# A change to a kernel

A Trainium2 kernel in Tile for eight cores. Each change is traced through the code before it is run; then its result is given, and at the end why.

## The inputs

From the reference program:

~~~python
D_MODEL = 1024
BATCH = 1
SEQ = 256
DEPTH = 2
GRID_W = 64
CTX_LEN = 256
N_MOD = 9
D_FF = 2816
N_BRANCH = 4
BRANCH_WIDTH = D_MODEL // 2
GLA_HEADS = 4
GLA_DV = BRANCH_WIDTH // GLA_HEADS
GLA_DK = GLA_DV // 2
GLA_RANK = 16
GLA_NORMALIZER = 16.0
GLA_CHUNK = 64
SGU_GROUPS = 4
SGU_GC = BRANCH_WIDTH // SGU_GROUPS
SGU_CHUNK = 128
FNET_GROUPS = 4
FNET_GC = BRANCH_WIDTH // FNET_GROUPS
CONV_TAPS = 3
EPS = 1e-6
IN_SIZES = (GLA_HEADS * GLA_DK, GLA_HEADS * GLA_DK, BRANCH_WIDTH, BRANCH_WIDTH, 2 * GLA_RANK,
            BRANCH_WIDTH, BRANCH_WIDTH, BRANCH_WIDTH, BRANCH_WIDTH, BRANCH_WIDTH, BRANCH_WIDTH)
COL_Q = GLA_HEADS * GLA_DK
COL_K = 2 * GLA_HEADS * GLA_DK
COL_V = COL_K + BRANCH_WIDTH
COL_R = COL_V + BRANCH_WIDTH
COL_A = COL_R + 2 * GLA_RANK
IN_WIDTH = COL_A + 6 * BRANCH_WIDTH
kernel_name = 'hybrid_gla_sgu_fnet_conv_dit_block'
_drawn_inputs = setup_float32
def setup_float32(seed: int = 0) -> dict:
    key = jax.random.key(0)
    ks = jax.random.split(key, 22)
    def nrm(k, shape, scale):
        return scale * jax.random.normal(k, shape, jnp.float32)
    return {
        'x': nrm(ks[0], (BATCH, SEQ, D_MODEL), 1.0),
        'c': nrm(ks[1], (BATCH, D_MODEL), 1.0),
        'ctx': nrm(ks[2], (BATCH, CTX_LEN, D_MODEL), 1.0),
        'c_ctx': nrm(ks[3], (D_MODEL,), 1.0),
        'w_ada': nrm(ks[4], (DEPTH, D_MODEL, N_MOD * D_MODEL), 0.5 * D_MODEL ** -0.5),
        'b_ada': nrm(ks[5], (DEPTH, N_MOD * D_MODEL), 0.02),
        'g_norm': 1.0 + nrm(ks[6], (DEPTH, 3, D_MODEL), 0.05),
        'w_ff1': nrm(ks[7], (DEPTH, 2, D_MODEL, D_FF), D_MODEL ** -0.5),
        'w_ff3': nrm(ks[8], (DEPTH, 2, D_MODEL, D_FF), D_MODEL ** -0.5),
        'w_ff2': nrm(ks[9], (DEPTH, 2, D_FF, D_MODEL), D_FF ** -0.5),
        'w_in': nrm(ks[10], (DEPTH, D_MODEL, IN_WIDTH), D_MODEL ** -0.5),
        'w_gla_a2': nrm(ks[11], (DEPTH, 2, GLA_RANK, GLA_HEADS * GLA_DK), GLA_RANK ** -0.5),
        'b_gla_a2': 2.0 + nrm(ks[12], (DEPTH, 2, GLA_HEADS * GLA_DK), 0.1),
        'g_gla_norm': 1.0 + nrm(ks[13], (DEPTH, GLA_HEADS, GLA_DV), 0.05),
        'w_sgu': nrm(ks[14], (DEPTH, SGU_GROUPS, SGU_CHUNK, SGU_CHUNK), 0.5 * SGU_CHUNK ** -0.5),
        'b_sgu': 1.0 + nrm(ks[15], (DEPTH, SGU_GROUPS, SGU_CHUNK), 0.1),
        'w_conv': nrm(ks[16], (DEPTH, CONV_TAPS, BRANCH_WIDTH), CONV_TAPS ** -0.5),
        'w_branch': nrm(ks[17], (DEPTH, N_BRANCH, BRANCH_WIDTH, D_MODEL), BRANCH_WIDTH ** -0.5),
        'w_gate': nrm(ks[18], (DEPTH, N_BRANCH, D_MODEL, D_MODEL), D_MODEL ** -0.5),
        'b_gate': nrm(ks[19], (DEPTH, N_BRANCH, D_MODEL), 0.02),
        'w_out': nrm(ks[20], (DEPTH, D_MODEL, D_MODEL), D_MODEL ** -0.5),
        'g_final': 1.0 + nrm(ks[21], (D_MODEL,), 0.05),
    }
def setup_float32(seed=0):
    import zlib
    import numpy as np
    out = dict(_drawn_inputs(seed))
    spreads = {}
    factors = {'b_gla_a2': 53.184, 'g_gla_norm': 7.203, 'b_gate': 8.0, 'w_gla_a2': 8.0, 'b_sgu': 2.702}
    for name, (base, spread) in spreads.items():
        noise = np.random.default_rng([zlib.crc32(name.encode()), seed]).standard_normal(out[name].shape)
        drawn = base * np.exp(spread * noise) if base else spread * noise
        out[name] = jnp.asarray(drawn.astype(out[name].dtype))
    for name, factor in factors.items():
        out[name] = (out[name] * factor).astype(out[name].dtype)
    return out
def setup_inputs():
    return {k: jnp.asarray(v).astype(jnp.bfloat16) for k, v in setup_float32(0).items()}
~~~

## The kernel

This version passes the check below. Parts that the changes do not touch are left out, as marked.

~~~python
import numpy as np
import ml_dtypes
import concourse.bass as bass
from concourse import mybir
BF = mybir.dt.bfloat16
F32 = mybir.dt.float32
ACT = mybir.ActivationFunctionType
ALU = mybir.AluOpType
GROUPS = [list(range(8))]
EPS = 1e-6
LEVELS = (64, 32, 16, 8, 4, 2, 1)
def input_shard_spec():
    eight = ("core_a", "core_b", "hbm")
    return {
        "x": (None, eight, None),
        "ctx": (None, eight, None),
        "w_ff1": (None, None, None, eight),
        "w_ff3": (None, None, None, eight),
        "w_ff2": (None, None, eight, None),
    }
def _constants():
    P = 128
    t = np.arange(P)
    S, T = t[:, None], t[None, :]
    mf, mb, masks_f, masks_b = [], [], [], []
    for h in LEVELS:
        base = T // (2 * h) * (2 * h)
        mid = base + h
        query = T >= mid
        mf.append(np.where(query, (S >= mid) & (S <= T), (S > T) & (S < mid)))
        mb.append(np.where(~query, (S >= T) & (S < mid), (S >= mid) & (S < T)))
        same = (S // (2 * h)) == (T // (2 * h))
        masks_f.append(same & (S < mid) & (T >= mid))
        masks_b.append(same & (S >= mid) & (T < mid))
    mf.append(S <= T)
    mb.append(S >= T)
    eye = np.eye(P)
    masks = masks_f + [2.0 * eye] + masks_b
    c = np.arange(P)
    ang = 2 * np.pi * np.outer(c, c) / P
    cs = np.concatenate([np.cos(ang), np.sin(ang)], axis=1)
    parts = dict(
        ident=eye,
        onesd=np.full((P, P), 1.0 / 1024),
        onesv=np.full((P, P), 1.0 / 128),
        ones=np.ones((P, P)),
        mkf=S > T,
        mkb=S < T,
        cs=cs,
        mf=np.concatenate(mf, axis=1),
        mb=np.concatenate(mb, axis=1),
        masks=np.concatenate(masks, axis=1),
    )
    offs, cols, o = {}, [], 0
    for k, v in parts.items():
        v = np.asarray(v, np.float32)
        offs[k] = (o, o + v.shape[1])
        o += v.shape[1]
        cols.append(v)
    table = np.concatenate(cols, axis=1).astype(ml_dtypes.bfloat16)
    cl = []
    for half in range(2):
        own = half * 128 + t
        other = (1 - half) * 128 + t
        sc = 1.0 / np.sqrt(256.0 * 128.0)
        blocks = []
        for f, sg in ((np.cos, 1.0), (np.sin, -1.0)):
            for src in (own, other):
                blocks.append(sg * sc * f(2 * np.pi * np.outer(src, own) / 256))
        cl.append(np.concatenate(blocks, axis=1))
    cl = np.stack(cl).astype(ml_dtypes.bfloat16)
    vec = np.zeros((2, P, 6), np.float32)
    fwd = (t < 64).astype(np.float32)
    for half in range(2):
        w = np.where(fwd > 0, half, 1 - half)
        vec[half, :, 0] = w
        vec[half, :, 1] = 1 - w
        vec[half, :, 2] = half
        vec[half, :, 3] = 1 - half
        vec[half, :, 4] = 1 - fwd
        vec[half, :, 5] = fwd
    return offs, table, cl, vec
class Plan:
    def __init__(self):
        self.clk = dict(pe=0.0, act=0.0, dve=0.0, pool=0.0)
        self.fin, self.acc, self.tags = {}, {}, {}
        self.coll = {}
        self.loads = []
        self.last = 0.0
    def alloc(self, t, tag, bufs):
        ring = self.tags.setdefault(tag, [])
        n = t.tensor.name
        self.fin[n] = self.acc[n] = 0.0
        if len(ring) >= bufs:
            old = min(ring, key=lambda o: self.acc[o])
            ring.remove(old)
            self.fin[n] = self.acc[n] = self.acc[old] + 0.15
        ring.append(n)
    def when(self, *aps):
        return max([self.fin.get(a.tensor.name, 0.0) for a in aps], default=0.0)
    def op(self, e, cost, outs, ins):
        t = max(self.clk[e], self.when(*outs) - 0.05 if e != "pe" else 0.0, self.when(*ins))
        for o in outs:
            t = max(t, self.fin.get(o.tensor.name, 0.0) if o.tensor.name not in self.wrote else 0.0)
        end = t + cost
        self.clk[e] = end
        vis = end + (0.2 if e == "pe" else 0.14)
        for o in outs:
            self.wrote.add(o.tensor.name)
            self.fin[o.tensor.name] = max(self.fin.get(o.tensor.name, 0.0), vis)
        for a in (*outs, *ins):
            self.acc[a.tensor.name] = max(self.acc.get(a.tensor.name, 0.0), vis)
        self.last = max(self.last, vis)
    wrote = set()
    def exchange(self, dst, src, stream, nbytes):
        t = max(self.when(src) + 0.45, self.coll.get(stream, 0.0) + 0.8)
        end = t + nbytes / 360e3 + 1.0
        self.coll[stream] = end
        self.acc[src.tensor.name] = max(self.acc.get(src.tensor.name, 0.0), end - 0.5)
        self.fin[dst.tensor.name] = self.acc[dst.tensor.name] = end
        self.last = max(self.last, end)
    def load(self, dst, nbytes, depth):
        t = max(self.loads[-1] if self.loads else 0.0, self.loads[-depth] + 2.0 if len(self.loads) >= depth else 0.0)
        end = max(t, self.when(dst) - 2.0) + nbytes / 330e3
        self.loads.append(end)
        self.fin[dst.tensor.name] = end + 2.2
class Modelled:
    def __init__(self, eng, name, plan):
        self.eng, self.name, self.plan = eng, name, plan
    def __getattr__(self, f):
        fn = getattr(self.eng, f)
        def call(*a, **k):
            aps = [v for v in (*a, *k.values()) if hasattr(v, "tensor")]
            outs = [aps[0]] + ([k["accum_out"]] if "accum_out" in k else [])
            ins = [v for v in aps if not any(v is o for o in outs)]
            n = aps[0].free_size()
            if self.name == "pe":
                cost = max(0.027, n * 0.00047 * (4 if aps[1].dtype == F32 else 1))
            elif self.name == "act":
                cost = 0.05 + n * 0.00096
            else:
                cost = 0.065 + n * 0.00104
            self.plan.op(self.name, cost, outs, ins)
            return fn(*a, **k)
        return call
class Tiles:
    def __init__(self, pool, plan, bufs):
        self.pool, self.plan, self.bufs = pool, plan, bufs
    def tile(self, shape, dtype, **k):
        t = self.pool.tile(shape, dtype, **k)
        self.plan.alloc(t, (id(self), k.get("tag") or k["name"]), k.get("bufs") or self.bufs)
        return t
def kernel(tc, ins, outs):
    nc = tc.nc
    plan = Plan()
    V0, A0, SP, PO = nc.vector, nc.scalar, nc.sync, nc.gpsimd
    V, A, PE = Modelled(V0, "dve", plan), Modelled(A0, "act", plan), Modelled(nc.tensor, "pe", plan)
    offs, table, cl_np, vec_np = _constants()
    tab_d = nc.inline_tensor(table, name="k_tab")
    cl_d = nc.inline_tensor(cl_np, name="k_cl")
    vec_d = nc.inline_tensor(vec_np, name="k_vec")
    from contextlib import ExitStack
    es = ExitStack()
    with es:
        cpool = Tiles(es.enter_context(tc.sbuf_pool(name="const", bufs=1)), plan, 1)
        wpool = Tiles(es.enter_context(tc.sbuf_pool(name="wts", bufs=1)), plan, 1)
        apool = Tiles(es.enter_context(tc.sbuf_pool(name="acts", bufs=1)), plan, 1)
        xpool = Tiles(es.enter_context(tc.sbuf_pool(name="xch", bufs=1)), plan, 1)
        ppool = Tiles(es.enter_context(tc.psum_pool(name="ps", bufs=8)), plan, 8)
        es.enter_context(tc.manual_schedule(engines={mybir.EngineType.PE}))
        def ps(shape, dt=F32):
            return ppool.tile(shape, dt, name="ps", tag="ps")
        def allgather(dst, src, stream):
            with tc.collective(replica_groups=GROUPS, shared_outs=[dst], sems=1, stream=stream) as cc:
                (recv,) = cc.sems
                inc = cc.remote_dma_broadcast_einops(dst, src, remote_sem=recv, repeat="R p f -> S p R f")
                cc.wait_inc(recv, inc, acquire=[dst])
            plan.exchange(dst, src, stream, dst.partition_size() * dst.free_size() * (4 if dst.dtype == F32 else 2))
        def alltoall(dst, src, stream):
            with tc.collective(replica_groups=GROUPS, shared_outs=[dst], sems=1, stream=stream) as cc:
                (recv,) = cc.sems
                inc = cc.remote_dma_broadcast_einops(dst, src, remote_sem=recv, rearrange="R p S f -> S p R f")
                cc.wait_inc(recv, inc, acquire=[dst])
            plan.exchange(dst, src, stream, dst.partition_size() * dst.free_size() * (4 if dst.dtype == F32 else 2))
        A0.preload_act_table_set("natural_log_exp_and_others")
        pid = SP.partition_id()
        grp = pid // 2
        half = pid % 2
        bp = pid // 4
        cq = pid % 4
        vpid = V0.partition_id()
        vhalf = vpid % 2
        flow = []
        IN_FLIGHT = 3
        def wload(out, in_, n, free=False):
            kk = out.shape[1]
            step = (kk + n - 1) // n
            for i in range(0, kk, step):
                j = min(kk, i + step)
                ins_ = SP.dma_start(out=out[:, i:j], in_=in_[:, i:j])
                if not free and len(flow) >= IN_FLIGHT:
                    tc.add_manual_dep(
                        ins_.ins, flow[-IN_FLIGHT].ins.name,
                        mybir.DependencyInfo(mybir.DependencyClass.Sync, mybir.DependencyReason.DATA),
                        reason="dma pacing",
                    )
                flow.append(ins_)
                p = out[:, i:j]
                plan.load(out, p.partition_size() * p.free_size() * 2, 99 if free else IN_FLIGHT)
        tab = cpool.tile([128, table.shape[1]], BF, name="tab")
        early = offs["cs"][0]
        def C(k):
            a, b = offs[k]
            return tab[:, a:b]
        crow = cpool.tile([16, 128], BF, name="crow")
        A0.dma_start(out=crow[0:8, :], in_=ins["c"][0, :].rearrange("(k p) -> k p", p=128))
        SP.dma_start(out=crow[8:16, :], in_=ins["c_ctx"].rearrange("(k p) -> k p", p=128))
        A0.dma_start(out=tab[:, :early], in_=tab_d[:, :early])
        xrow = []
        for s, nm in enumerate(("x", "ctx")):
            t = xpool.tile([32, 1024], BF, name="xrow", tag=f"snd{s}")
            A0.dma_start(out=t[:], in_=ins[nm][0])
            xrow.append(t)
        wada = {}
        def load_ada(l, part, n, free=False):
            w = (384, 768)[part]
            t = wada[l, part] = wpool.tile([128, 8, w], BF, name=f"wada{l}{part}", tag=f"wada{part}")
            off = pid * w + (0, 3072)[part]
            wload(t[:], ins["w_ada"][l, :, bass.ds(off, w)].rearrange("(k p) c -> p k c", p=128), n, free)
        load_ada(0, 0, 2, True)
        vra = cpool.tile([128, 128], BF, name="vra")
        A0.dma_start(out=vra[0:72, :], in_=ins["b_ada"][0].rearrange("(r p) -> r p", p=128))
        A0.dma_start(out=vra[72:120, :], in_=ins["g_norm"].rearrange("l n (k p) -> (l n k) p", p=128))
        vrb = cpool.tile([128, 128], BF, name="vrb")
        A0.dma_start(out=vrb[0:72, :], in_=ins["b_ada"][1].rearrange("(r p) -> r p", p=128))
        A0.dma_start(out=vrb[72:80, :], in_=ins["g_final"].rearrange("(k p) -> k p", p=128))
        ffw = {}
        def load_ffn(l, j, free=False):
            a = wpool.tile([128, 8, 352], BF, name="w1", tag="w1", bufs=2)
            b = wpool.tile([128, 8, 352], BF, name="w3", tag="w3", bufs=2)
            c = wpool.tile([128, 3, 1024], BF, name="w2", tag="w2", bufs=2)
            wload(a[:], ins["w_ff1"][l, j].rearrange("(k p) c -> p k c", p=128), 2, free)
            wload(b[:], ins["w_ff3"][l, j].rearrange("(k p) c -> p k c", p=128), 2, free)
            wload(c[:, 0:2, :], ins["w_ff2"][l, j, 0:256, :].rearrange("(k p) c -> p k c", p=128), 2)
            wload(c[0:96, 2:3, :], ins["w_ff2"][l, j, 256:352, :].rearrange("(k p) c -> p k c", p=96), 1)
            ffw[l, j] = (a, b, c)
        load_ffn(0, 0, True)
        vec = cpool.tile([128, 6], F32, name="vec")
        SP.dma_start(out=vec[:], in_=vec_d[bass.ds(half, 1)].rearrange("o p c -> (o p) c"))
        for l in range(2):
            for b in range(2):
                SP.dma_start(
                    out=vrb[80 + 4 * l + 2 * b : 82 + 4 * l + 2 * b, :],
                    in_=ins["b_gate"][l, bass.ds(bp * 2 + b, 1), bass.ds(cq * 256, 256)].rearrange("o (c p) -> (o c) p", p=128),
                )
            SP.dma_start(
                out=vrb[88 + 3 * l : 91 + 3 * l, :], in_=ins["w_conv"][l, :, bass.ds(grp * 128, 128)]
            )
            SP.dma_start(
                out=vrb[94 + l : 95 + l, :], in_=ins["g_gla_norm"][l, bass.ds(grp, 1), :]
            )
        load_ada(0, 1, 4)
        mxw, hold = {}, {}
        def load_mixer(l):
            d = {}
            win = ins["w_in"][l].rearrange("(k p) c -> p k c", p=128)
            d["wty"] = wpool.tile([128, 8, 512], BF, name="wty", tag="wty")
            off = pid * 512 + 512 + ((pid + 6) // 8) * 32
            wload(d["wty"][:], win[:, :, bass.ds(off, 512)], 4)
            d["wqk"] = wpool.tile([128, 8, 128], BF, name="wqk", tag="wqk")
            d["wa"] = wpool.tile([128, 8, 32], BF, name="wa", tag="wa")
            wload(d["wqk"][:, :, 0:64], win[:, :, bass.ds(grp * 64, 64)], 1)
            wload(d["wqk"][:, :, 64:128], win[:, :, bass.ds(grp * 64 + 256, 64)], 1)
            wload(d["wa"][:], win[:, :, 1536:1568], 1)
            if l == 1:
                d["wv"] = wpool.tile([128, 8, 128], BF, name="wv", tag="wv")
                wload(d["wv"][:], win[:, :, bass.ds(grp * 128 + 512, 128)], 1)
            else:
                wload(tab[:, early:].unsqueeze(1)[:, :, 0:1408], tab_d[:, early:early + 1408].rearrange("p (o c) -> p o c", o=1), 1)
                wload(tab[:, early:].unsqueeze(1)[:, :, 1408:2816], tab_d[:, early + 1408:early + 2816].rearrange("p (o c) -> p o c", o=1), 1)
                wload(tab[:, early:].unsqueeze(1)[:, :, 2816:], tab_d[:, early + 2816:].rearrange("p (o c) -> p o c", o=1), 1)
                cl = hold["cl"] = cpool.tile([128, 4, 128], BF, name="cl")
                SP.dma_start(out=cl[:], in_=cl_d[bass.ds(half, 1)].rearrange("o p (b c) -> (o p) b c", b=4))
            d["wa2"] = cpool.tile([128, 128], BF, name=f"wa2_{l}")
            PO.memset(d["wa2"][:], 0.0)
            d["ba2"] = cpool.tile([1, 2, 64], BF, name=f"ba2_{l}")
            for r in range(8):
                o = 32 * (r // 2) + 16 * (r % 2)
                SP.dma_start(
                    out=d["wa2"][o : o + 16, 64 * (r % 2) : 64 * (r % 2) + 64],
                    in_=ins["w_gla_a2"][l, r % 2, :, bass.ds(grp * 64, 64)],
                )
            SP.dma_start(out=d["ba2"][:], in_=ins["b_gla_a2"][l : l + 1, :, bass.ds(grp * 64, 64)])
            d["ws"] = cpool.tile([128, 128], BF, name=f"ws_{l}")
            SP.dma_start(out=d["ws"][:], in_=ins["w_sgu"][l, bass.ds(grp, 1)].rearrange("o i j -> (o i) j"))
            d["bs"] = cpool.tile([1, 128], BF, name=f"bs_{l}")
            SP.dma_start(out=d["bs"][:], in_=ins["b_sgu"][l, bass.ds(grp, 1), :])
            d["wg"] = wpool.tile([128, 2, 8, 256], BF, name="wg", tag="wg")
            d["wbr"] = wpool.tile([128, 2, 4, 256], BF, name="wbr", tag="wbr")
            for b in range(2):
                wload(
                    d["wg"][:, b],
                    ins["w_gate"][l, bass.ds(bp * 2 + b, 1), :, bass.ds(cq * 256, 256)].rearrange("o (k p) c -> p (o k) c", p=128), 2,
                )
            for b in range(2):
                wload(
                    d["wbr"][:, b],
                    ins["w_branch"][l, bass.ds(bp * 2 + b, 1), :, bass.ds(cq * 256, 256)].rearrange("o (k p) c -> p (o k) c", p=128), 1,
                )
            d["wo"] = wpool.tile([128, 2, 1024], BF, name="wo", tag="wo")
            wload(d["wo"][:], ins["w_out"][l, bass.ds(cq * 256, 256), :].rearrange("(k p) c -> p k c", p=128), 2)
            mxw[l] = d
        epsc = cpool.tile([128, 1], F32, name="epsc")
        V.memset(epsc[:], EPS)
        def sig_into(o, x, scale=-1.0, bias=0.0):
            A.activation(o, x, ACT.Exp, scale=scale, bias=bias)
            A.activation(o, o, ACT.Ln, bias=1.0)
            A.activation(o, o, ACT.Exp, scale=-1.0)
        def rsqrt(y, x):
            A.activation(y, x, ACT.Ln, bias=epsc[:])
            A.activation(y, y, ACT.Exp, scale=-0.5)
        pt = ps([128, 16], BF)
        PE.transpose(pt[:], crow[:], C("ident")[0:16, 0:16])
        csg = cpool.tile([128, 16], F32, name="csg")
        sig_into(csg[:], pt[:])
        csp = cpool.tile([128, 8, 2], BF, name="csp")
        V.tensor_tensor(
            csp[:].rearrange("p k s -> p s k"),
            csg[:].rearrange("p (s k) -> p s k", s=2), pt[:].rearrange("p (s k) -> p s k", s=2), ALU.mult,
        )
        sT = []
        for s in range(2):
            pt = ps([128, 8, 32], BF)
            for k in range(8):
                PE.transpose(pt[:, k, :], xrow[s][:, k * 128 : (k + 1) * 128], C("ident")[0:32, 0:32])
            t = cpool.tile([128, 8, 32], F32, name=f"sT{s}")
            V.tensor_copy(t[:], pt[:])
            sT.append(t)
        def vec_t(src, rows, nm):
            p = ps([128, 128], BF)
            PE.transpose(p[:, 0:rows], src[0:rows, :], C("ident")[0:rows, 0:rows])
            t = cpool.tile([128, rows], F32, name=nm)
            V.tensor_copy(t[:], p[:, 0:rows])
            return t
        mod, hT, mods = {}, {}, {}
        def adaln_mm(l, part, ntile):
            w = wada[l, part]
            pt = ps([128, ntile, 2])
            for t in range(ntile):
                for k in range(8):
                    PE.matmul(
                        pt[:, t, :], w[:, k, t * 128 : (t + 1) * 128], csp[:, k, :], start=(k == 0), stop=(k == 7)
                    )
            snd = cpool.tile([128, ntile * 2], F32, name=f"msnd{l}{part}")
            V.tensor_copy(snd[:], pt[:].rearrange("p t s -> p (t s)"))
            rcv = cpool.tile([128, 8, ntile * 2], F32, name=f"mrcv{l}{part}")
            allgather(rcv[:], snd[:], "m")
            return rcv
        def adaln_out(l, part, ntile, rcv, bias):
            m = cpool.tile([128, 8 * ntile, 2], F32, name=f"mod{l}{part}")
            V.tensor_tensor(
                m[:], rcv[:].rearrange("p r (t s) -> p (r t) s", s=2),
                bias.unsqueeze(2).to_broadcast([128, 8 * ntile, 2]), ALU.add,
            )
            mods[l, part] = m
        def mod_scale(l, n, sc):
            a = cpool.tile([128, 8, 2], F32, name=f"A{l}{n}")
            V.scalar_tensor_tensor(
                a[:], sc, 1.0, hold["gnorm"][:, l, n, :].unsqueeze(2).to_broadcast([128, 8, 2]), ALU.add, ALU.mult
            )
            return a
        def mod_first(l):
            m = mods[l, 0]
            g0 = cpool.tile([128, 8, 2], F32, name=f"G{l}0")
            mod[l, 0] = [mod_scale(l, 0, m[:, 8:16, :]), m[:, 0:8, :], g0]
            return g0, m
        def mod_gate(l):
            V.tensor_scalar(mod[l, 0][2][:], mods[l, 0][:, 16:24, :], 0.5, None, ALU.mult)
        def mod_rest(l):
            m = mods[l, 1]
            mod[l, 1] = [mod_scale(l, 1, m[:, 8:16, :]), m[:, 0:8, :], m[:, 16:24, :]]
            g2 = cpool.tile([128, 8, 2], F32, name=f"G{l}2")
            V.tensor_scalar(g2[:], m[:, 40:48, :], 0.5, None, ALU.mult)
            mod[l, 2] = [mod_scale(l, 2, m[:, 32:40, :]), m[:, 24:32, :], g2]
        def bcast(v, s):
            return v[:, :, s : s + 1].to_broadcast([128, 8, 32])
        tasks, events = [], {}
        def spawn(prio, gen, at=0.0):
            tasks.append([prio, len(tasks), gen, at, None])
        def run():
            while tasks:
                now = plan.clk["pe"]
                def ready(t):
                    if isinstance(t[4], str):
                        return max(t[3], events[t[4]]) if t[4] in events else None
                    return t[3]
                cand = [(ready(t), t) for t in tasks]
                cand = [(r, t) for r, t in cand if r is not None]
                assert cand, [t[4] for t in tasks]
                now = max(now, min(r for r, _ in cand))
                t = min((t for r, t in cand if r <= now + SLACK), key=lambda t: (t[0], t[1]))
                t[4] = None
                try:
                    y = next(t[2])
                except StopIteration:
                    tasks.remove(t)
                    continue
                t[3] = 0.0
                if isinstance(y, str):
                    t[4] = y
                elif isinstance(y, int):
                    t[0] = y
                elif y is not None:
                    t[3] = plan.when(*(y if isinstance(y, tuple) else (y,)))
        SLACK = 0.0
        def signal(ev, *aps):
            events[ev] = plan.when(*aps)
        def finish(gen):
            try:
                while True:
                    next(gen)
            except StopIteration as e:
                return e.value
        def rms(s):
            sq = apool.tile([128, 8, 32], BF, name="sq", tag=f"sq{s}")
            A.activation(sq[:], sT[s][:], ACT.Square)
            yield sq
            pm = ps([128, 32])
            for k in range(8):
                PE.matmul(pm[:], C("onesd"), sq[:, k, :], start=(k == 0), stop=(k == 7))
            rstd = apool.tile([128, 32], F32, name="rstd", tag=f"rstd{s}")
            rsqrt(rstd[:], pm[:])
            return rstd[:].unsqueeze(1).to_broadcast([128, 8, 32])
        def t_norm(s, l, n, rstd=None):
            sc, sh = mod[l, n][0], mod[l, n][1]
            xa = apool.tile([128, 8, 32], F32, name="xa", tag=f"xa{s}")
            if rstd is None:
                rstd = yield from rms(s)
            V.tensor_tensor(xa[:], sT[s][:], bcast(sc[:], s), ALU.mult)
            x2 = apool.tile([128, 8, 32], F32, name="x2", tag=f"x2{s}")
            V.tensor_tensor(x2[:], xa[:], rstd, ALU.mult)
            h = apool.tile([128, 8, 32], BF, name="hs", tag=f"hs{s}")
            V.tensor_tensor(h[:], x2[:], bcast(sh, s), ALU.add)
            t = xpool.tile([128, 8, 8, 32], BF, name="hT", tag=f"hT{s}")
            allgather(t[:].rearrange("p r k t -> p r (k t)"), h[:].rearrange("p k t -> p (k t)"), s)
            hT[s] = t
            yield t
        def proj(out, w, s):
            o = out.rearrange("p (r t) -> p r t", t=32)
            for k in range(8):
                PE.matmul(o, w(k), hT[s][:, :, k, :], start=(k == 0), stop=(k == 7))
        def t_tail(s, G, nk, lhs, mov, done=None):
            snd = xpool.tile([128, 8, 8, 32], BF, name="ysnd", tag=f"snd{s}")
# ... lines 454 to 472 left out
            rcv = xpool.tile([128, 8, 8, 32], BF, name="yrcv", tag=f"rcv{s}", bufs=2)
# ... lines 474 to 480 left out
        def t_ffn(s, l, j, n, done=None):
            w1, w3, w2 = ffw[l, j]
            yield w1, w3, hT[s]
            gT = apool.tile([128, 3, 256], BF, name="gT", tag=f"gT{s}")
            sp = ((0, 128), (128, 128), (256, 96))
            sas = {}
            for w, m in ((0, 0), (0, 1), (1, 0), (0, 2), (1, 1), (1, 2)):
                m0, mw = sp[m]
                p = ps([128, 256])
                proj(p[0:mw], lambda k: (w1, w3)[w][:, k, m0 : m0 + mw], s)
                if w == 0:
                    sa = sas[m] = apool.tile([128, 256], F32, name="sa", tag=f"sa{s}", bufs=2)
                    sig_into(sa[0:mw], p[0:mw])
                    V.tensor_tensor(sa[0:mw], sa[0:mw], p[0:mw], ALU.mult)
                else:
                    V.tensor_tensor(gT[0:mw, m, :], sas[m][0:mw], p[0:mw], ALU.mult)
                yield (gT, w2) if (w, m) == (1, 2) else None
            kw = (128, 128, 96)
            yield from t_tail(
                s, mod[l, n][2], 3,
                lambda k, dt: w2[0 : kw[k], k, dt * 128 : (dt + 1) * 128],
                lambda k: gT[0 : kw[k], k, :], done,
            )
        def transp(dst, src, rows=128):
            PE.transpose(dst, src, C("ident")[0:rows, 0:rows])
        def t_gla_prep(s, l, natural, g):
# ... lines 507 to 517 left out
            aT = apool.tile([128, 2, 128], BF, name="aT", tag=f"aT{s}")
# ... lines 519 to 523 left out
            kT = apool.tile([128, 2, 128], BF, name="kT", tag=f"kT{s}")
            qT = apool.tile([128, 128], BF, name="qT", tag=f"qT{s}")
# ... lines 526 to 538 left out
            ab = apool.tile([128, 256], F32, name="ab", tag=f"ab{s}")
# ... lines 540 to 543 left out
            gg = apool.tile([128, 256], F32, name="gg", tag=f"gg{s}")
            gh = apool.tile([128, 2, 2, 64], BF, name="gh", tag=f"gh{s}")
            gl = apool.tile([128, 2, 2, 64], BF, name="gl", tag=f"gl{s}")
# ... lines 547 to 553 left out
            kt = apool.tile([128, 2, 64], BF, name="kt", tag=f"kt{s}")
# ... lines 555 to 564 left out
            ek = apool.tile([128, 2, 2, 64], BF, name="ek", tag=f"ek{s}")
            A.activation(ek[:], pk[:], ACT.Exp, scale=1.0 / 16)
            tot = apool.tile([128, 2], F32, name="tot", tag=f"tot{s}")
            V.tensor_copy(tot[:], pt[:])
            kh = apool.tile([128, 2, 2, 64], BF, name="kh", tag=f"kh{s}")
# ... lines 570 to 573 left out
        def t_gla_levels(s, g):
            E = apool.tile([128, 8, 128], BF, name="E", tag=f"E{s}")
# ... lines 576 to 588 left out
            Q = apool.tile([128, 8, 128], BF, name="Q", tag=f"Q{s}")
            K = apool.tile([128, 7, 128], BF, name="K", tag=f"K{s}")
# ... lines 591 to 594 left out
        def local_v(s, l, order):
# ... lines 596 to 598 left out
            vf = apool.tile([128, 2, 128], BF, name="vf", tag="vf")
# ... lines 600 to 605 left out
            vt = apool.tile([128, 2, 128], BF, name="vt", tag=f"vt{s}")
# ... lines 607 to 609 left out
        def token_order(natural):
            if natural:
                return [slice(0, 128), slice(128, 256)]
            return [bass.ds(vhalf * 128, 128), bass.ds((1 - vhalf) * 128, 128)]
        def final_state(l, kv_own, kv_oth, tot, ci):
            tt = apool.tile([128, 2], F32, name="tt", tag="tt")
            V.tensor_tensor(tt[:, 0:1], tot[:, 1:2], vec[:, ci + 1 : ci + 2], ALU.mult)
            V.tensor_tensor(tt[:, 1:2], tot[:, 0:1], vec[:, ci : ci + 1], ALU.mult)
            te = apool.tile([128, 2], F32, name="te", tag="te")
            A.activation(te[:], tt[:], ACT.Exp, scale=1.0 / 16)
            s1 = apool.tile([128, 128], F32, name="s1", tag="s1")
            V.tensor_scalar(s1[:], kv_own, te[:, 0:1], None, ALU.mult)
            s0 = cpool.tile([128, 128], F32, name=f"s0_{l}")
            V.scalar_tensor_tensor(s0[:], kv_oth, te[:, 1:2], s1[:], ALU.mult, ALU.add)
            hold["s0", l] = s0
            signal(f"state{l}", s0)
        def t_ctx_state(l):
            g = {}
            vt = yield from local_v(1, l, token_order(True))
            yield from t_gla_prep(1, l, True, g)
            pkv = ps([128, 2, 128])
            for o in range(2):
                PE.matmul(pkv[:, o, :], g["kh"][:, o].rearrange("p r c -> p (r c)"), vt[:, o, :], start=True, stop=True)
            final_state(l, pkv[:, 0, :], pkv[:, 1, :], g["tot"], 4)
            yield
        def t_front(s, l, x):
            d = mxw[l]
            yield d["wty"], hT[s]
            snd = xpool.tile([128, 4, 2, 256], BF, name="psnd", tag=f"snd{s}")
# ... lines 639 to 646 left out
            rcv = xpool.tile([128, 8, 2, 128], BF, name="prcv", tag=f"rcv{s}", bufs=2)
# ... lines 648 to 653 left out
        def t_gates(s, l, x):
            d = mxw[l]
            th = apool.tile([128, 2, 2, 256], BF, name="th", tag=f"th{s}")
            x["th"] = th
            yield d["wg"], hT[s]
            for b in range(2):
                for ct in range(2):
# ... lines 661 to 663 left out
                    e = apool.tile([128, 256], F32, name="ge", tag="ge", bufs=2)
# ... lines 665 to 669 left out
        def t_gla(s, l, x):
# ... lines 671 to 674 left out
            Si = apool.tile([128, 128], BF, name="Si", tag=f"Si{s}")
            yield from t_gla_levels(s, g)
            Q, K = g["Q"], g["K"]
            MA = apool.tile([128, 15, 128], BF, name="MA", tag=f"MA{s}")
# ... lines 679 to 696 left out
            if s == 1:
# ... lines 698 to 700 left out
                vt = apool.tile([128, 2, 128], BF, name="vt", tag="vt1")
# ... lines 702 to 708 left out
            else:
                pv = ps([128, 128], BF)
                transp(pv[:], rcv[:, 0, 1, :])
                vo = apool.tile([128, 128], BF, name="vo", tag="vo")
# ... lines 713 to 715 left out
                vt = apool.tile([128, 1, 128], BF, name="vt", tag="vt0")
# ... lines 717 to 720 left out
                kvo = apool.tile([128, 128], F32, name="kvo", tag="kvo")
                V.tensor_copy(kvo[:], pkv[:])
                te = apool.tile([128, 1], F32, name="tex", tag="tex")
                A.activation(te[:], tot[:, 1:2], ACT.Exp, scale=1.0 / 16)
            rt = apool.tile([128, 128], F32, name="rt", tag=f"rt{s}")
            sig_into(rt[:], rcv[:, 1, 0, :])
            sr = apool.tile([128, 128], F32, name="sr", tag=f"sr{s}")
            V.tensor_tensor(sr[:], rt[:], rcv[:, 1, 0, :], ALU.mult)
            yield
            if s == 0:
                yield f"state{l}"
                s0 = hold["s0", l]
                t1 = apool.tile([128, 128], F32, name="sm1", tag="sm1")
# ... lines 734 to 741 left out
            ss = apool.tile([128, 1], F32, name="oss", tag=f"oss{s}")
            sq = apool.tile([128, 128], F32, name="osq", tag=f"osq{s}")
            A.activation(sq[:], po[:], ACT.Square, scale=128.0 ** -0.5, accum_out=ss[:])
            rs = apool.tile([128, 1], F32, name="ors", tag=f"ors{s}")
            rsqrt(rs[:], ss[:])
            on = apool.tile([128, 128], BF, name="on", tag=f"on{s}")
            V.tensor_scalar(on[:], po[:], rs[:], None, ALU.mult)
            yield on
            pT = ps([128, 128], BF)
            transp(pT[:], on[:])
            V.scalar_tensor_tensor(br[:, 0, :], pT[:], hold["ggla"][:, l : l + 1], sr[:], ALU.mult, ALU.mult)
            signal(x["ev"] + "o", sr)
            events[x["ev"] + "o"] = plan.clk["dve"] + 0.1
            yield
        def t_rest(s, l, x):
            d = mxw[l]
            br = x["br"]
            yield x["ev"] + "p"
            rcv = x["rcv"]
            pz = ps([128, 128], BF)
            transp(pz[:], rcv[:, 3, 0, :])
            zr = apool.tile([128, 128], F32, name="zr", tag=f"zr{s}")
            A.copy(zr[:], pz[:])
            st = apool.tile([128, 6], F32, name="bst", tag=f"bst{s}")
            V.bn_stats(st[:], zr[:])
            ag = apool.tile([128, 2], F32, name="bag", tag=f"bag{s}")
            V.bn_aggr(ag[:], st[:])
            rv = apool.tile([128, 1], F32, name="brv", tag=f"brv{s}")
            rsqrt(rv[:], ag[:, 1:2])
            z = apool.tile([128, 128], BF, name="z", tag=f"z{s}")
            V.tensor_scalar(z[:], zr[:], ag[:, 0:1], rv[:], ALU.subtract, ALU.mult)
            px = ps([128, 2, 256])
            for o in range(2):
                PE.matmul(px[:, o, :], rcv[:, 4, o, :], C("cs"), start=True, stop=True)
            xc = apool.tile([128, 2, 256], BF, name="xc", tag=f"xc{s}")
            A.copy(xc[:], px[:])
            cw = hold["wconv"]
            if s == 0:
                zp = apool.tile([128, 2, 66], BF, name="zp0", tag=f"zp0{s}")
                PO.memset(zp[:], 0.0)
                r2 = lambda a: a.rearrange("p (r t) -> p r t", r=2)
                V.tensor_tensor(zp[:, :, 1:65], r2(rcv[:, 6, 0, :]), r2(rcv[:, 7, 0, :]), ALU.mult)
                taps = [zp[:, :, i : i + 64] for i in range(3)]
                shp = [128, 2, 64]
            else:
                zp = apool.tile([128, 1, 130], BF, name="zp1", tag=f"zp1{s}")
                r2 = lambda a: a.unsqueeze(1)
                V.tensor_tensor(zp[:, :, 1:129], r2(rcv[:, 6, 0, :]), r2(rcv[:, 7, 0, :]), ALU.mult)
                V.scalar_tensor_tensor(
                    zp[:, 0, 0:1], rcv[:, 6, 1, 127:128], vec[:, 2:3], rcv[:, 7, 1, 127:128], ALU.mult, ALU.mult
                )
                V.scalar_tensor_tensor(
                    zp[:, 0, 129:130], rcv[:, 6, 1, 0:1], vec[:, 3:4], rcv[:, 7, 1, 0:1], ALU.mult, ALU.mult
                )
                taps = [zp[:, :, i : i + 128] for i in range(3)]
                shp = [128, 1, 128]
            y = apool.tile(shp, F32, name="cy", tag=f"cy{s}")
            V.tensor_scalar(y[:], taps[0], cw[:, 3 * l : 3 * l + 1], None, ALU.mult)
            for i in (1, 2):
                V.scalar_tensor_tensor(y[:], taps[i], cw[:, 3 * l + i : 3 * l + i + 1], y[:], ALU.mult, ALU.add)
            V.tensor_tensor(r2(br[:, 3, :]), y[:], r2(rcv[:, 5, 0, :]), ALU.mult)
            yield xc
            pf = ps([128, 128])
            i = 0
            for f in range(2):
                for o in range(2):
                    PE.matmul(
                        pf[:], xc[:, o, f * 128 : (f + 1) * 128], hold["cl"][:, 2 * f + o, :], start=(i == 0), stop=(i == 3)
                    )
                    i += 1
            A.copy(br[:, 2, :], pf[:])
            yield z
            if "wsT" not in d:
                mixer_consts(l)
            pS = ps([128, 128])
            PE.matmul(pS[:], z[:], d["wsT"][:], start=True, stop=False)
            PE.matmul(pS[:], C("ones")[0:1, :], d["bs"][:], start=False, stop=True)
            V.tensor_tensor(br[:, 1, :], rcv[:, 2, 0, :], pS[:], ALU.mult)
            events[x["ev"] + "r"] = plan.clk["dve"] + 0.1
            yield
        def t_back(s, l, x, done):
            d = mxw[l]
            br = x["br"]
            yield x["ev"] + "r"
            yield x["ev"] + "o"
            snd = xpool.tile([128, 2, 4, 256], BF, name="bsnd", tag=f"snd{s}")
            for b in (1, 0):
                V.tensor_copy(
                    snd[:, b], br[:, 2 * b : 2 * b + 2, :].rearrange("p b t -> p (b t)").unsqueeze(1).to_broadcast([128, 4, 256])
                )
            rcv = xpool.tile([128, 8, 2, 128], BF, name="brcv", tag=f"rcv{s}", bufs=2)
            alltoall(
                rcv[:].rearrange("p r b t -> p r (b t)"), snd[:].rearrange("p b q t -> p (b q) t"), s
            )
            yield rcv
            yield x["ev"] + "g"
            th = x["th"]
            m = apool.tile([128, 2, 256], BF, name="m", tag=f"m{s}")
            for ct in range(2):
                tm = []
                for b in range(2):
                    p = ps([128, 2, 128])
                    for g in range(4):
                        PE.matmul(
                            p[:], d["wbr"][:, b, g, ct * 128 : (ct + 1) * 128], rcv[:, 2 * g : 2 * g + 2, b, :],
                            start=(g == 0), stop=(g == 3),
                        )
                    t = apool.tile([128, 256], F32, name="tm", tag=f"tm{b}")
                    V.tensor_tensor(t[:], th[:, b, ct, :], p[:].rearrange("p h t -> p (h t)"), ALU.mult)
                    tm.append(t)
                V.tensor_tensor(m[:, ct, :], tm[0][:], tm[1][:], ALU.add)
                yield m if ct else None
            yield from t_tail(
                s, mod[l, 1][2], 2,
                lambda k, dt: d["wo"][:, k, dt * 128 : (dt + 1) * 128],
                lambda k: m[:, k, :], done,
            )
        def t_mixer(s, l, pr, done):
            x = dict(ev=f"m{s}{l}", br=apool.tile([128, 4, 128], BF, name="br", tag=f"br{s}"))
            spawn(pr[0], t_gla(s, l, x))
            spawn(pr[2], t_rest(s, l, x))
            spawn(pr[1], t_gates(s, l, x))
            yield from t_front(s, l, x)
            yield pr[2]
            yield from t_back(s, l, x, done)
        def mixer_consts(l):
            d = mxw[l]
            p = ps([128, 128], BF)
            transp(p[:], d["ws"][:])
            d["wsT"] = cpool.tile([128, 128], BF, name=f"wsT{l}")
            V.tensor_copy(d["wsT"][:], p[:])
        def setup_b():
            vtb = vec_t(vrb, 96, "vtb")
            hold["vtb"] = vtb
            hold["gfin"] = vtb[:, 72:80]
            bg = cpool.tile([128, 8], F32, name="bg")
            V.tensor_scalar(bg[:], vtb[:, 80:88], -1.0, None, ALU.mult)
            hold["bg"] = bg
            hold["wconv"] = vtb[:, 88:94]
            hold["ggla"] = vtb[:, 94:96]
        rstd0 = [finish(rms(0)), finish(rms(1))]
        rcv0 = adaln_mm(0, 0, 3)
        vta = vec_t(vra, 120, "vta")
        hold["gnorm"] = vta[:, 72:120].rearrange("p (l n k) -> p l n k", l=2, n=3)
        load_mixer(0)
        def t_ada0():
            yield wada[0, 1]
            r = adaln_mm(0, 1, 6)
            setup_b()
            yield r
            adaln_out(0, 1, 6, r, vta[:, 24:72])
            mod_rest(0)
            signal("ada0")
        def t_ada1():
            vtb = hold["vtb"]
            r = adaln_mm(1, 0, 3)
            yield r
            adaln_out(1, 0, 3, r, vtb[:, 0:24])
            mod_first(1)
            mod_gate(1)
            r = adaln_mm(1, 1, 6)
            yield r
            adaln_out(1, 1, 6, r, vtb[:, 24:72])
            mod_rest(1)
            signal("ada1")
        def t_load():
            load_ffn(0, 1)
            yield "ada0"
            load_ada(1, 0, 2)
            load_ada(1, 1, 4)
            yield "f00_0"
            yield "f00_1"
            load_ffn(1, 0)
            yield wada[1, 0], wada[1, 1]
            yield from t_ada1()
            yield "x00_0"
            yield "x00_1"
            load_mixer(1)
            signal("mx1")
            yield "f01_0"
            yield "f01_1"
            load_ffn(1, 1)
            signal("ff11")
        def t_x():
            yield from t_norm(0, 0, 0, rstd0[0])
            yield from t_ffn(0, 0, 0, 0, "f00_0")
            yield "ada0"
            yield from t_norm(0, 0, 1)
            yield from t_mixer(0, 0, (0, 1, 0), "x00_0")
            yield from t_norm(0, 0, 2)
            yield "ffw01"
            yield from t_ffn(0, 0, 1, 2, "f01_0")
            yield "ada1"
            yield from t_norm(0, 1, 0)
            yield from t_ffn(0, 1, 0, 0)
            yield from t_norm(0, 1, 1)
            yield "mx1"
            yield from t_mixer(0, 1, (0, 1, 0), "x10_0")
            yield from t_norm(0, 1, 2)
            yield "ff11"
            yield from t_ffn(0, 1, 1, 2)
        def t_c():
            yield from t_norm(1, 0, 0, rstd0[1])
            mod_gate(0)
            yield from t_ffn(1, 0, 0, 0, "f00_1")
            yield "ada0"
            yield from t_norm(1, 0, 1)
            yield from t_mixer(1, 0, (0, 3, 2), "x00_1")
            yield from t_norm(1, 0, 2)
            yield "ffw01"
            yield from t_ffn(1, 0, 1, 2, "f01_1")
            yield "ada1"
            yield from t_norm(1, 1, 0)
            yield from t_ffn(1, 1, 0, 0)
            yield from t_norm(1, 1, 1)
            yield "mx1"
            yield from t_ctx_state(1)
        adaln_out(0, 0, 3, rcv0, vta[:, 0:24])
        mod_first(0)
        signal("ffw01")
        spawn(0, t_x())
        spawn(0, t_c())
        spawn(1, t_ada0())
        spawn(4, t_load())
        run()
        rstd = finish(rms(0))
        xa = apool.tile([128, 8, 32], F32, name="xa", tag="xa0")
        V.tensor_tensor(xa[:], sT[0][:], hold["gfin"].unsqueeze(2).to_broadcast([128, 8, 32]), ALU.mult)
        xo = apool.tile([128, 8, 32], BF, name="xo", tag="xo")
        V.tensor_tensor(xo[:], xa[:], rstd, ALU.mult)
        pf = ps([32, 8, 128], BF)
        for k in range(8):
            transp(pf[:, k, :], xo[:, k, :])
        orow = xpool.tile([32, 1024], BF, name="orow", tag="hT1")
        V.tensor_copy(orow[:], pf[:].rearrange("p k d -> p (k d)"))
        oall = wpool.tile([32, 8, 1024], BF, name="oall", tag="wada1")
        allgather(oall[:], orow[:], 0)
        SP.dma_start(out=outs[0][0].rearrange("(r p) c -> p r c", p=32), in_=oall[:])
~~~

## The check

Each version is built for the chip and then run in the instruction-level simulator with its race detector on. The run must end, and the outputs must be finite and agree with the reference within bounds. A version can fail by a data race, a semaphore race, a deadlock, NaN or inf, wrong values, a read of memory that it has not written, or a refusal by the build. The simulator fills memory that was never written with NaN and refuses most reads of bytes that still belong to an earlier tile. Tile gives a tile its slot at its first write; tiles of one tag take their slots in the order in which the code first writes them, while other ready work may be reordered; a deadlock over slots is found when the kernel is built. The race detector takes semaphore waits and drains, with what follows from them, as order. Queue order serves between TensorE's matmuls and transposes, except in the row-tile case below; on another engine it does not order a compute instruction's write after an earlier compute instruction's read, whatever the distance. It also counts as data races, when nothing orders them, two engines on one PSUM bank and 32-partition quadrant, reads included; two matmuls from different row tiles of one tiling mode into one bank and quadrant; and two Pool instructions in which different Q7 cores both read or both write the same 16 partitions, the cores being counted from each operand's start partition. A wait on an engine's compute instruction covers its earlier compute instructions. Most reads of SBUF or PSUM bytes last written under another tensor's name are refused, padding included.

## Change 1, to the kernel above

~~~diff
--- before.py
+++ after.py
@@ -167,7 +167,7 @@
         apool = Tiles(es.enter_context(tc.sbuf_pool(name="acts", bufs=1)), plan, 1)
         xpool = Tiles(es.enter_context(tc.sbuf_pool(name="xch", bufs=1)), plan, 1)
         ppool = Tiles(es.enter_context(tc.psum_pool(name="ps", bufs=8)), plan, 8)
-        es.enter_context(tc.manual_schedule(engines={mybir.EngineType.PE}))
+        es.enter_context(tc.manual_schedule(engines={mybir.EngineType.PE, mybir.EngineType.Activation, mybir.EngineType.DVE}))
         def ps(shape, dt=F32):
             return ppool.tile(shape, dt, name="ps", tag="ps")
         def allgather(dst, src, stream):
@@ -946,7 +946,7 @@
             yield from t_ffn(1, 0, 0, 0, "f00_1")
             yield "ada0"
             yield from t_norm(1, 0, 1)
-            yield from t_mixer(1, 0, (0, 3, 2), "x00_1")
+            yield from t_mixer(1, 0, (2, 3, 2), "x00_1")
             yield from t_norm(1, 0, 2)
             yield "ffw01"
             yield from t_ffn(1, 0, 1, 2, "f01_1")
@@ -960,7 +960,7 @@
         mod_first(0)
         signal("ffw01")
         spawn(0, t_x())
-        spawn(0, t_c())
+        spawn(2, t_c())
         spawn(1, t_ada0())
         spawn(4, t_load())
         run()
~~~

### Trace

1. Hunk 1 adds Activation and DVE to `manual_schedule(engines=...)`, which held only PE; all tags and the eight PSUM slots of `ps` are affected by order only. Hunk 2 changes the context mixer's `pr` from (0, 3, 2) to (2, 3, 2), so `t_gla(1, 0, x)` starts at priority 2, as does its `t_front` via the parent. Hunk 3 spawns `t_c()` at 2 instead of 0. No shape, byte count, semaphore or operand changes.

2. Hunk 1: ACT and DVE now run in written order, as PE already does. Can written order block itself? Only if a tile's first write precedes the last access of the tile whose slot it needs. Test `sa{s}`, two slots: order (0,0), (0,1), (1,0), (0,2), (1,1), (1,2). Trip one writes sa0, trip two sa1, trip three reads sa0 into `gT`, trip four takes sa0's slot, trip five reads sa1, the last reads sa2. Each reuse follows the last read.

3. Tags without a stream suffix are where two tasks can meet, among them `tm0`, `tm1`, `tt`, `te`, `s1`. In `t_back` both `tm` tiles are written and consumed by `V.tensor_tensor(m[:, ct, :], tm[0][:], tm[1][:], ALU.add)` before `yield m if ct else None`. `final_state` has no yield. `ge` has two slots and its use lies in left-out lines.

4. Do stream tags invert? `rcv{s}` has two slots: `prcv`, `brcv`, then `yrcv` in `prcv`'s slot. `t_back` waits for events "r" and "o" before writing `bsnd`, and these follow the printed `prcv` reads of `t_rest` and `t_gla`. `hT{s}` is rewritten by the next `t_norm`, after `t_tail`; `t_back` first waits for "g", whose signal is in left-out lines. `snd{s}` is sequential.

5. `ps`: in the printed parts a bank is filled and evacuated before the task yields, for example `pz`, `px`, `pf`, `pS`. A task holding one across a yield leaves seven slots for others. Bank sharing between live tiles does not arise, since each tile owns its bank; the Trainium skill's PSUM page calls two engines on one bank and quadrant a collision, and Tile orders accesses within a tile.

6. Hunk 3 changes which task writes first. `mod_first(0)` creates `g0` without writing it; `mod_gate(0)` writes it, and only `t_c` calls that, after its first `t_norm`. `t_x` passes the same `mod[0, 0][2]` as G to `t_tail`. Can `t_x` read G before the write is traced?

7. First trips: `t_x` runs to `yield t` and waits for its gather, about 2.9 µs in the model. `t_ada0` yields on `wada[0, 1]`. `t_c` has readiness 0, so it runs its norm and yields its own `hT`, roughly 1 µs later than stream 0. `t_load` then has readiness 0 and issues `load_ffn(0, 1)`, so `ffw[0, 1]` exists long before use.

8. Next, `t_x` wakes and keeps PE through six projections, 8 × 256 × 0.00047 ≈ 0.96 µs each, about 5.8 µs. `yield (gT, w2)` waits on DVE, whose modelled end is strictly later than the PE clock. `t_c` is ready by then and runs `mod_gate(0)`, unless `t_ada0` at priority 1 takes the gap with `adaln_mm(0, 1, 6)`, 48 × 8 × 0.027 ≈ 10.4 µs of PE.

9. In that second case `t_x` enters `t_tail` first. The body is left out, so where G is read is not visible. The visible signature allocates `ysnd` and then `yrcv`; G's shape [128, 8, 2] with `bcast` matches the [128, 8, 32] residual `sT`. An exchange wait before G would open another gap, and `t_ada0` would have no PE work left. Not closed by a printed line, but no printed line shows an early read.

10. Other cross-task values: `hold["vtb"]` is set by `setup_b` before `ada0`; `mxw[1]` is behind `mx1`; `ffw[1, 0]` is loaded before `t_ada1` signals `ada1`. `t_load` needs `f00_1`, `x00_1` and `f01_1` from the lowered `t_c`, but `t_x` then stops at `ada1`, `mx1` or `ff11` at the latest, leaving `t_c` to be chosen.

11. Hunk 2: stream 0's `t_gla` waits at `yield f"state{l}"` for `s0`, produced by the lowered `t_gla(1, 0)` for layer 0. The wait is an event, so `s0` is traced before its reader.

12. Forecast: written order is a feasible order for the three engines in all printed parts. The riskiest access is stream 0's read of `g0`; the `yield (gT, w2)` gap lets `mod_gate(0)` in unless `t_ada0` occupies it. A pass is expected.

Verdict before the run: it passes the check (chance of passing: 80 in 100).

### Result

The version read memory that it had not written, or went out of bounds.

~~~text
concourse.bass_interp.WorkerFailure: Worker process crashed during simulation: 1 (exit code 1), 2 (exit code 1), 3 (exit code 1), 4 (exit code 1), 5 (exit code 1), 6 (exit code 1), 7 (exit code 1), 8 (exit code 1)
Worker 1 raised RuntimeError: Attempt to read data for sbuf tensor G00_300 (id: 42) accessed memory that's uninitialized
(The other workers' errors are in this exception's `raised`, and on stderr.)
~~~

## Trying a fix

The message names sbuf tensor G00_300 (id 42), read before any write; Worker 1's error is shown, and workers 1 to 8 all crashed. The name fits `g0` of `mod_first(0)`, named `f"G{l}0"`. `mod_first(0)` only allocates it; `mod_gate(0)` alone writes it, and only `t_c` calls that, after its first `t_norm`. `spawn(2, t_c())` set the fault off: `t_ada0` at 1 and `t_x` at 0 now go before a ready `t_c`, so `t_x` enters `t_tail` with `mod[0, 0][2]` first and likely reads G there, in left-out lines. An event in `t_x` could order this, but would hold it for the lowered task. Calling `mod_gate(0)` beside `mod_first(0)`, before both spawns, puts the write ahead of both readers. `t_ada1` already pairs `mod_first(1)` with `mod_gate(1)`.

~~~diff
--- before.py
+++ after.py
@@ -943,5 +943,4 @@
         def t_c():
             yield from t_norm(1, 0, 0, rstd0[1])
-            mod_gate(0)
             yield from t_ffn(1, 0, 0, 0, "f00_1")
             yield "ada0"
@@ -959,4 +958,5 @@
         adaln_out(0, 0, 3, rcv0, vta[:, 0:24])
         mod_first(0)
+        mod_gate(0)
         signal("ffw01")
         spawn(0, t_x())
~~~

`adaln_out(0, 0, 3, ...)` has traced the write of `mods[0, 0]`, and the gate follows it before any task starts, so both streams read a written G. The patch adds no tile, byte or semaphore, and its one DVE instruction waits for nothing that `mod_first(0)` does not already need. What remains is a second fault hidden behind this one, in left-out lines whose order the lowered priorities changed. Chance of passing: 86 in 100.

The patched version passed the check.

The patched version passed, so a traced write of `g0` ahead of both tasks is enough; it was not run on a chip. It cures the fault and keeps every line of the change. The gate's DVE instruction now precedes both streams' first norms. At equal priority `t_x`, spawned first, already went before a ready `t_c`; at this point only `t_ada0` newly goes before it. That `t_tail` reads G before any wait was a guess at left-out lines.

## Why change 1 failed

The deciding rule is that Tile draws dependencies from the accesses already traced for a tile. A read emitted before the only write has no earlier writer to wait for.

Before the change no event stated the order either. `run()` picks the ready task with the lowest `(t[0], t[1])`, and `t_c` at 0 beat `t_ada0` at 1 in a gap of `t_x` in which both were ready, likely the one at `yield (gT, w2)`. That protection rested on the modelled clock, and the exact wake times were not printed.

A chip would be harmed too (not run): the gate would be whatever bytes the SBUF slot held.

The trace in hindsight. Step 9 went wrong, with step 12 resting on it: "An exchange wait before G would open another gap". As a conditional that may hold, but no printed line puts such a wait before the read; the forecast assumed that `t_c` would win some gap before it. Step 6 had asked the right question and step 8 had named the rival. The printed code showed no event between `mod_gate(0)` and `t_x`, and a `min` that prefers 1 to 2. The patched version needs no gap at all.

Step 8's "48 × 8 × 0.027 ≈ 10.4 µs" is false. `adaln_mm(0, 1, 6)` issues 6 × 8 = 48 matmuls, each at 0.027, about 1.3 µs. The gap after the last projection is roughly 0.2 + 0.33 + 0.14 = 0.67 µs when neither DVE backlog nor `w2` delays it, so even the smaller figure can outlast it.

Step 9's "`t_ada0` would have no PE work left" does not help, since that says nothing of when G is read. The trace named no second fault, and the patched run showed none.

To carry over. When a change lowers a task's priority in an order-emitting scheduler like this `run()`, list every tile that this task writes and another task reads, and require an event or a fixed order between the two. A read emitted ahead of the write gets no dependency on it.
